# A change to a kernel

A Trainium2 kernel in Tile. Each change is traced through the code before it is run; then its result is given, and at the end why.

## The inputs

From the reference program:

~~~python
D_MODEL = 2048
BATCH = 1
SEQ = 256
DEPTH = 1
D_FF = 5632
FFN_RES_SCALE = 0.5
FOURIER_WIDTH = D_MODEL // 2
FOURIER_GROUPS = 4
FOURIER_GROUP_DIM = FOURIER_WIDTH // FOURIER_GROUPS
LRU_WIDTH = D_MODEL // 2
LRU_HEADS = 8
LRU_HEAD_DIM = LRU_WIDTH // LRU_HEADS
LRU_C = 8.0
N_DIRECTIONS = 2
CONV_WIDTH = 4
CONV_PAD_LEFT = 2
CONV_PAD_RIGHT = CONV_WIDTH - 1 - CONV_PAD_LEFT
N_BRANCHES = 2
IN_WIDTH = FOURIER_WIDTH + 2 * LRU_WIDTH + N_BRANCHES * D_MODEL
RMS_EPS = 1e-6
kernel_name = 'hybrid_fnet_rglru_macaron_encoder'
_drawn_inputs = setup_inputs
def setup_inputs(seed: int = 0) -> dict:
    key = jax.random.key(seed)
    ks = jax.random.split(key, 24)
    L, D, F = DEPTH, D_MODEL, D_FF
    H, Hd = LRU_HEADS, LRU_HEAD_DIM
    def nrm(k, shape, fan_in):
        return jax.random.normal(k, shape, jnp.float32) * (fan_in ** -0.5)
    def gain(k, shape):
        return 1.0 + 0.01 * jax.random.normal(k, shape, jnp.float32)
    def bias(k, shape):
        return 0.01 * jax.random.normal(k, shape, jnp.float32)
    a_c = jax.random.uniform(ks[14], (L, N_DIRECTIONS, H, Hd), jnp.float32, 0.9, 0.999)
    s_lam = a_c ** (1.0 / LRU_C)
    lru_lambda = jnp.log(s_lam) - jnp.log1p(-s_lam)
    return {
        'x': jax.random.normal(ks[0], (BATCH, SEQ, D), jnp.float32),
        'ffn1_norm': gain(ks[1], (L, D)),
        'ffn1_w_gate': nrm(ks[2], (L, D, F), D),
        'ffn1_w_up': nrm(ks[3], (L, D, F), D),
        'ffn1_w_down': nrm(ks[4], (L, F, D), F),
        'mix_norm': gain(ks[5], (L, D)),
        'w_in': nrm(ks[6], (L, D, IN_WIDTH), D),
        'b_gates': bias(ks[7], (L, N_BRANCHES, D)),
        'conv_w': nrm(ks[8], (L, CONV_WIDTH, LRU_WIDTH), CONV_WIDTH),
        'conv_b': bias(ks[9], (L, LRU_WIDTH)),
        'lru_wa': nrm(ks[10], (L, N_DIRECTIONS, H, Hd, Hd), Hd),
        'lru_ba': bias(ks[11], (L, N_DIRECTIONS, H, Hd)),
        'lru_wx': nrm(ks[12], (L, N_DIRECTIONS, H, Hd, Hd), Hd),
        'lru_bx': bias(ks[13], (L, N_DIRECTIONS, H, Hd)),
        'lru_lambda': lru_lambda,
        'proj_a': nrm(ks[15], (L, FOURIER_WIDTH, D), FOURIER_WIDTH),
        'proj_b': nrm(ks[16], (L, LRU_WIDTH, D), LRU_WIDTH),
        'w_out': nrm(ks[17], (L, D, D), D),
        'ffn2_norm': gain(ks[18], (L, D)),
        'ffn2_w_gate': nrm(ks[19], (L, D, F), D),
        'ffn2_w_up': nrm(ks[20], (L, D, F), D),
        'ffn2_w_down': nrm(ks[21], (L, F, D), F),
        'final_norm': gain(ks[22], (D,)),
    }
def setup_inputs(seed=0):
    import zlib
    import numpy as np
    out = dict(_drawn_inputs(seed))
    spreads = {}
    factors = {'ffn1_norm': 8.0,
     'mix_norm': 23.437,
     'b_gates': 46.238,
     'lru_ba': 64.0,
     'lru_bx': 53.038,
     'ffn2_norm': 63.893,
     'final_norm': 32.016,
     'conv_b': 8.0}
    for name, (base, spread) in spreads.items():
        noise = np.random.default_rng([zlib.crc32(name.encode()), seed]).standard_normal(out[name].shape)
        drawn = base * np.exp(spread * noise) if base else spread * noise
        out[name] = __import__('jax').numpy.asarray(drawn.astype(out[name].dtype))
    for name, factor in factors.items():
        out[name] = (out[name] * factor).astype(out[name].dtype)
    return out
~~~

## The kernel

This version passes the check below.

~~~python
from contextlib import ExitStack
import concourse.bass as bass
import concourse.tile as tile
from concourse import mybir
from concourse._compat import with_exitstack
F32 = mybir.dt.float32
F32R = mybir.dt.float32r
AF = mybir.ActivationFunctionType
ALU = mybir.AluOpType
P = 128
T = 256
D = 2048
F = 5632
KD = D // P
KF = F // P
NH = 8
EPS = 1e-6
CH = 16
PC = 8
C_G1, C_GM, C_G2, C_GF = 0, 16, 32, 48
C_BG = 64
C_CW = 96
C_CB = 128
C_BA = 136
C_BX = 152
C_LAM = 168
NPAR = 184
@with_exitstack
def encoder_kernel(ctx: ExitStack, tc, xT, par, tab, gu1, dn1, win, gates_w, proj, wout, gu2, dn2, outT):
    nc = tc.nc
    ACT, DVE = nc.scalar, nc.vector
    const = ctx.enter_context(tc.tile_pool(name="const", bufs=1))
    wraw = ctx.enter_context(tc.tile_pool(name="wraw", bufs=3))
    wspl = ctx.enter_context(tc.tile_pool(name="wspl", bufs=4))
    unit = ctx.enter_context(tc.tile_pool(name="unit", bufs=30))
    work = ctx.enter_context(tc.tile_pool(name="work", bufs=2))
    psum = ctx.enter_context(tc.tile_pool(name="psum", bufs=4, space=bass.MemoryType.PSUM))
    x = const.tile([P, KD, T], F32, name="x")
    pr = const.tile([P, NPAR], F32, name="pr")
    nc.scalar.dma_start(pr, par)
    ones = const.tile([P, P], F32, name="ones")
    DVE.memset(ones, 1.0)
    def unit_tile(dt, shape=(P, 2, 512), name="u"):
        return unit.tile(list(shape), dt, tag="u", name=name)
    def new_ps():
        return psum.tile([P, 2, 512], F32, tag="ps", name="ps")
    def col(c):
        return pr[:, c:c + 1]
    streams = [("gu1", gu1), ("dn1", dn1), ("win", win), ("gates", gates_w), ("proj", proj), ("wout", wout),
               ("gu2", gu2), ("dn2", dn2)]
    chunks, first_piece = [], {}
    for nm, ap in streams:
        first_piece[nm] = len(chunks) * (CH // PC)
        chunks += [ap[c] for c in range(ap.shape[0])]
    NPIECE = len(chunks) * (CH // PC)
    raws, pieces = {}, {}
    st = {"load": 0, "prep": 0}
    def load_upto(c):
        while st["load"] <= min(c, len(chunks) - 1):
            r = wraw.tile([P, CH * P], F32, tag="raw", name="raw")
            if st["load"] == 0:
                for h in range(CH // PC):
                    for j in range(2 * h, 2 * h + 2):
                        nc.scalar.dma_start(x[:, 4 * j:4 * j + 2, :], xT[:, 4 * j:4 * j + 2, :])
                        nc.scalar.dma_start(x[:, 4 * j + 2:4 * j + 4, :], xT[:, 4 * j + 2:4 * j + 4, :])
                    cs = slice(h * PC * P, (h + 1) * PC * P)
                    nc.sync.dma_start(r[:, cs], chunks[0][:, cs])
            else:
                nc.sync.dma_start(r, chunks[st["load"]])
            raws[st["load"]] = r
            st["load"] += 1
    def prep_upto(q):
        while st["prep"] <= min(q, NPIECE - 1):
            i = st["prep"]
            c, h = divmod(i, CH // PC)
            load_upto(c + 2)
            src = raws[c][:, h * PC * P:(h + 1) * PC * P]
            hi = wspl.tile([P, PC * P], F32R, tag="whi", name="whi")
            lo = wspl.tile([P, PC * P], F32R, tag="wlo", name="wlo")
            ACT.copy(hi, src)
            DVE.tensor_tensor(lo, src, hi.bitcast(F32), ALU.subtract)
            pieces[i] = (hi, lo)
            if h == CH // PC - 1:
                del raws[c]
            st["prep"] += 1
    LOOK = 2
    def run_stream(nm, ops, tile0=0):
        base = first_piece[nm] + tile0 // PC
        for q0 in range(0, len(ops), PC):
            q = base + q0 // PC
            prep_upto(q + LOOK)
            hi, lo = pieces.pop(q)
            group = ops[q0:q0 + PC]
            for t, (o, mv, first, last, done) in enumerate(group):
                nc.tensor.matmul(o[:, 0:512], lhsT=hi[:, t * P:(t + 1) * P], rhs=mv(0, 512), start=first, stop=False)
            for t, (o, mv, first, last, done) in enumerate(group):
                nc.tensor.matmul(o[:, 0:256], lhsT=lo[:, t * P:(t + 1) * P], rhs=mv(0, 256), start=False, stop=last)
            for (o, mv, first, last, done) in group:
                if done is not None:
                    done()
    class Pair:
        def __init__(self):
            self.ps = None
        def side(self, i):
            def get():
                if self.ps is None:
                    self.ps = new_ps()
                return self.ps[:, i, :]
            return get
    class Lazy:
        def __init__(self, get):
            self.get, self.v = get, None
        def __getitem__(self, k):
            if self.v is None:
                self.v = self.get()
            return self.v[k]
    def pair_ops(movs0, movs1, done, cut=None):
        pair = Pair()
        sides = [(Lazy(pair.side(0)), movs0), (Lazy(pair.side(1)), movs1)]
        n = len(movs0)
        cut = cut or n
        ops = []
        for k0, k1 in ((0, cut), (cut, n)):
            for i, (o, movs) in enumerate(sides):
                for k in range(k0, k1):
                    ops.append((o, movs[k], k == 0, k == n - 1,
                                (lambda: done(pair.ps)) if i == 1 and k == n - 1 else None))
        return ops
    def mov(tile_, i):
        return lambda a, b: tile_[:, i, a:b]
    def gather(ps, scale=None, name="t"):
        s = work.tile([P, 2, T], F32, tag="s", name="s")
        ACT.copy(s, ps[:, :, 256:512])
        t = work.tile([P, 2, T], F32, tag="t", name=name, bufs=3)
        DVE.tensor_tensor(t, ps[:, :, 0:256], s, ALU.add)
        return t
    def times_r(out, t, R):
        DVE.tensor_tensor(out, t, R.unsqueeze(1).to_broadcast([P, 2, T]), ALU.mult)
    def split_to(src, hi, lo):
        ACT.copy(hi, src)
        DVE.tensor_tensor(lo, src, hi.bitcast(F32), ALU.subtract)
    def gain_split(j, cg, mt):
        for i in range(2):
            k = 2 * j + i
            ACT.activation(mt[:, i, 0:256], x[:, k, :], AF.Copy, scale=col(cg + k))
            DVE.scalar_tensor_tensor(mt[:, i, 256:512], x[:, k, :], col(cg + k),
                                     mt[:, i, 0:256].bitcast(F32), ALU.mult, ALU.subtract)
    def sq_acc(j, acc):
        sq = acc if j == 0 else work.tile([P, 2, T], F32, tag="sq", name="sq", bufs=1)
        ACT.activation(sq, x[:, 2 * j:2 * j + 2, :], AF.Square)
        if j:
            DVE.tensor_tensor(acc, acc, sq, ALU.add)
    def rms_scale(acc):
        ps = new_ps()
        for i in range(2):
            nc.tensor.matmul(ps[:, 0, 0:256], lhsT=ones, rhs=acc[:, i, :], start=i == 0, stop=i == 1)
        ss = work.tile([P, 2, T], F32, tag="s", name="ss")
        ms, sd = ss[:, 0, :], ss[:, 1, :]
        DVE.tensor_scalar(ms, ps[:, 0, 0:256], 1.0 / D, EPS, ALU.mult, ALU.add)
        ACT.activation(sd, ms, AF.Sqrt)
        ye = work.tile([P, 2, T], F32, tag="t", name="ye", bufs=3)
        y, e = ye[:, 0, :], ye[:, 1, :]
        DVE.reciprocal(y, sd)
        DVE.tensor_tensor(e, ms, y, ALU.mult)
        DVE.tensor_tensor(e, e, y, ALU.mult)
        DVE.tensor_scalar(e, e, -0.5, 1.5, ALU.mult, ALU.add)
        R = work.tile([P, T], F32, tag="R", name="R")
        DVE.tensor_tensor(R, y, e, ALU.mult)
        return R
    def new_acc():
        return work.tile([P, 2, T], F32, tag="acc", name="acc")
    def ffn(gu_nm, dn_nm, m, R_get, after):
        G = []
        ops = []
        def gate_up(f):
            def done(ps):
                R = R_get()
                t = gather(ps)
                times_r(t, t, R)
                sl = work.tile([P, T], F32, tag="sl", name="sl")
                ACT.activation(sl, t[:, 0, :], AF.Silu)
                g = work.tile([P, T], F32, tag="g", name="g")
                DVE.tensor_tensor(g, sl, t[:, 1, :], ALU.mult)
                if f % 2 == 0:
                    G.append(unit_tile(F32R, name="G"))
                split_to(g, G[f // 2][:, f % 2, 0:256], G[f // 2][:, f % 2, 256:512])
            movs = [mov(m[k // 2], k % 2) for k in range(KD)]
            return pair_ops(movs, movs, done, KD // 2)
        for f in range(KF):
            ops += gate_up(f)
        run_stream(gu_nm, ops)
        ops = []
        for j in range(KD // 2):
            movs = [mov(G[k // 2], k % 2) for k in range(KF)]
            def done(ps, j=j):
                residual(ps, j, 0.5)
                after(j)
            ops += pair_ops(movs, movs, done)
        run_stream(dn_nm, ops)
    def residual(ps, j, scale):
        xs = x[:, 2 * j:2 * j + 2, :]
        s = work.tile([P, 2, T], F32, tag="s", name="s")
        ACT.activation(s, ps[:, :, 256:512], AF.Copy, scale=scale)
        DVE.tensor_tensor(s, s, xs, ALU.add)
        DVE.scalar_tensor_tensor(xs, ps[:, :, 0:256], scale, s, ALU.mult, ALU.add)
    class Norm:
        def __init__(self, cg):
            self.cg, self.m, self.R, self.acc = cg, [], None, None
        def moving(self, j):
            mt = unit_tile(F32R, name="m")
            gain_split(j, self.cg, mt)
            self.m.append(mt)
        def square(self, j):
            if j == 0:
                self.acc = new_acc()
            sq_acc(j, self.acc)
        def tile_ready(self, j):
            self.moving(j)
            self.square(j)
        def scale(self):
            if self.R is None:
                self.R = rms_scale(self.acc)
            return self.R
    sp8 = const.tile([P, 16], F32, name="sp8")
    nsp8 = const.tile([P, 16], F32, name="nsp8")
    def tables():
        t1h, t1l, tch, tsh = (unit_tile(F32R, name=n) for n in ("t1h", "t1l", "tch", "tsh"))
        tb = unit_tile(F32, name="tb")
        nc.scalar.dma_start(tb, tab)
        ACT.copy(t1h[:, :, 0:256], tb[:, :, 0:256])
        ACT.activation(t1h[:, :, 256:512], tb[:, :, 256:512], AF.Copy, scale=-1.0)
        DVE.tensor_tensor(t1l[:, :, 0:256], tb[:, :, 0:256], t1h[:, :, 0:256].bitcast(F32), ALU.subtract)
        DVE.scalar_tensor_tensor(t1l[:, :, 256:512], tb[:, :, 256:512], -1.0,
                                 t1h[:, :, 256:512].bitcast(F32), ALU.mult, ALU.subtract)
        for src, dst in ((tb[:, :, 0:256], tch), (tb[:, :, 256:512], tsh)):
            split_to(src, dst[:, :, 0:256], dst[:, :, 256:512])
        return t1h, t1l, tch, tsh
    def decay():
        lam = pr[:, C_LAM:C_LAM + 16]
        ab = work.tile([P, 16], F32, tag="sm1", name="ab", bufs=1)
        ACT.activation(ab, lam, AF.Abs)
        ex = work.tile([P, 16], F32, tag="sm2", name="ex", bufs=1)
        ACT.activation(ex, ab, AF.Exp, scale=-1.0)
        dn = work.tile([P, 16], F32, tag="sm3", name="dn", bufs=1)
        DVE.tensor_scalar(dn, ex, 2.0, None, ALU.add)
        DVE.reciprocal(dn, dn)
        z = work.tile([P, 16], F32, tag="sm4", name="z", bufs=1)
        DVE.tensor_tensor(z, ex, dn, ALU.mult)
        z2 = work.tile([P, 16], F32, tag="sm5", name="z2", bufs=1)
        DVE.tensor_tensor(z2, z, z, ALU.mult)
        acc = work.tile([P, 16], F32, tag="sm6", name="pacc", bufs=1)
        DVE.memset(acc, 2.0 / 19)
        for n in range(17, 0, -2):
            DVE.tensor_tensor(acc, acc, z2, ALU.mult)
            DVE.tensor_scalar(acc, acc, 2.0 / n, None, ALU.add)
        DVE.tensor_tensor(acc, acc, z, ALU.mult)
        mx = work.tile([P, 16], F32, tag="sm7", name="mx", bufs=1)
        DVE.tensor_scalar(mx, lam, -1.0, 0.0, ALU.mult, ALU.max)
        DVE.tensor_tensor(mx, mx, acc, ALU.add)
        DVE.tensor_scalar(sp8, mx, 8.0, None, ALU.mult)
        DVE.tensor_scalar(nsp8, mx, -8.0, None, ALU.mult)
    def mix(nm, after):
        m, R_get = nm.m, nm.scale
        movs = [mov(m[k // 2], k % 2) for k in range(KD)]
        zhl, v, vhl, gl, gates, yhl = [], [], [], [], [], []
        def win_pairs(n, done):
            ops = []
            for j in range(n):
                ops += pair_ops(movs, movs, lambda ps, j=j: done(j, ps), KD // 2)
            return ops
        def rec_done(j, ps):
            R = R_get()
            t = gather(ps)
            zp = work.tile([P, 2, 260], F32, tag="zp", name="zp", bufs=1)
            DVE.memset(zp[:, :, 0:2], 0.0)
            DVE.memset(zp[:, :, 258:260], 0.0)
            times_r(zp[:, :, 2:258], t, R)
            if j % 2 == 0:
                v.append(unit_tile(F32, (P, 4, T), name="v"))
            vt = v[j // 2]
            vh = unit_tile(F32R, name="vh")
            for i in range(2):
                h = 2 * j + i
                o = vt[:, 2 * (j % 2) + i, :]
                w = [col(C_CW + 4 * h + k) for k in range(4)]
                ACT.activation(o, zp[:, i, 0:256], AF.Identity, scale=w[0], bias=col(C_CB + h))
                for k in range(1, 4):
                    DVE.scalar_tensor_tensor(o, zp[:, i, k:k + 256], w[k], o, ALU.mult, ALU.add)
            vs = vt[:, 2 * (j % 2):2 * (j % 2) + 2, :]
            split_to(vs, vh[:, :, 0:256], vh[:, :, 256:512])
            vhl.append(vh)
        def four_done(j, ps):
            t = gather(ps)
            times_r(t, t, R_get())
            zt = unit_tile(F32R, name="zt")
            split_to(t, zt[:, :, 0:256], zt[:, :, 256:512])
            zhl.append(zt)
        def gelu_done(j, ps):
            t = gather(ps)
            times_r(t, t, R_get())
            if j % 2 == 0:
                gl.append(unit_tile(F32, (P, 4, T), name="gl"))
            ACT.activation(gl[j // 2][:, 2 * (j % 2):2 * (j % 2) + 2, :], t, AF.Gelu_apprx_tanh)
        def gate_done(d, ps):
            t = gather(ps)
            times_r(t, t, R_get())
            if d % 2 == 0:
                gates.append(unit_tile(F32, (P, 4, T), name="gt"))
            for b in range(2):
                ACT.activation(gates[d // 2][:, 2 * (d % 2) + b, :], t[:, b, :], AF.Sigmoid, bias=col(C_BG + 16 * b + d))
        ahl = []
        def dft_channels(g):
            zt = zhl[g]
            ps = new_ps()
            for b in range(2):
                seq = [(t1h, 0), (t1l, 0), (t1h, 1)]
                n = 0
                for k in range(2):
                    for tabl, lo in seq:
                        nc.tensor.matmul(ps[:, b, :], lhsT=zt[:, k, 256 * lo + b * P:256 * lo + (b + 1) * P],
                                         rhs=tabl[:, k, :], start=n == 0, stop=n == 5)
                        n += 1
            ah = unit_tile(F32R, name="ah")
            al = unit_tile(F32R, name="al")
            split_to(ps, ah, al)
            ahl.append((ah, al))
        def dft_tokens(g):
            ah, al = ahl[g]
            po = new_ps()
            for b in range(2):
                n = 0
                for k in range(2):
                    for half, tabl in ((0, tch), (1, tsh)):
                        c0 = 256 * half + b * P
                        nc.tensor.matmul(po[:, b, :], lhsT=ah[:, k, c0:c0 + P], rhs=tabl[:, k, :], start=n == 0, stop=False)
                        nc.tensor.matmul(po[:, b, 0:256], lhsT=al[:, k, c0:c0 + P], rhs=tabl[:, k, 0:256],
                                         start=False, stop=n == 3)
                        n += 1
            t = gather(po)
            yt = unit_tile(F32R, name="ya")
            split_to(t, yt[:, :, 0:256], yt[:, :, 256:512])
            yhl.append(yt)
        def gelu_dft_done(j, ps):
            gelu_done(j, ps)
            if j < 3:
                dft_channels(j + 1)
            dft_tokens(j)
        ri, us, yb = {}, {}, []
        def lru_gate_done(h, which, ps):
            t = gather(ps)
            if (which, h // 2) not in ri:
                ri[which, h // 2] = unit_tile(F32, (P, 2, 2, T), name="ri")
            o = ri[which, h // 2]
            for d in range(2):
                ACT.activation(o[:, h % 2, d, :], t[:, d, :], AF.Sigmoid, bias=col((C_BA, C_BX)[which] + 2 * h + d))
        def lru_tanh(c):
            for p in (2 * c, 2 * c + 1):
                u = us[p] = unit_tile(F32, (P, 2, 2, T), name="uu")
                for i in range(2):
                    h = 2 * p + i
                    for d in range(2):
                        ACT.activation(u[:, i, d, :], ri[0, p][:, i, d, :], AF.Tanh, scale=sp8[:, 2 * h + d:2 * h + d + 1])
        def lru_exp(c):
            for p in (2 * c, 2 * c + 1):
                r = ri[0, p]
                for i in range(2):
                    h = 2 * p + i
                    for d in range(2):
                        ACT.activation(r[:, i, d, :], r[:, i, d, :], AF.Exp, scale=nsp8[:, 2 * h + d:2 * h + d + 1])
        def lru_root(c):
            for p in (2 * c, 2 * c + 1):
                a, u, ig = (z.rearrange("p a b t -> p (a b t)") for z in (ri[0, p], us[p], ri[1, p]))
                q = unit_tile(F32, (P, 4 * T), name="q")
                DVE.tensor_tensor(q, a, a, ALU.mult)
                DVE.scalar_tensor_tensor(u, q, 1.0, u, ALU.add, ALU.mult)
                ACT.activation(u, u, AF.Sqrt)
                DVE.tensor_tensor(u, u, ig, ALU.mult)
        def lru_scan(p):
            a, u = ri[0, p], us[p]
            vv = v[p // 2][:, 2 * (p % 2):2 * (p % 2) + 2, :]
            DVE.tensor_tensor(u, u, vv.unsqueeze(2).to_broadcast([P, 2, 2, T]), ALU.mult)
            for i in range(2):
                DVE.tensor_tensor_scan(u[:, i, 0, :], a[:, i, 0, :], u[:, i, 0, :], 0.0, ALU.mult, ALU.add)
                DVE.tensor_tensor_scan(u[:, i, 1, ::-1], a[:, i, 1, ::-1], u[:, i, 1, ::-1], 0.0, ALU.mult, ALU.add)
            y = work.tile([P, 2, T], F32, tag="t", name="yr", bufs=3)
            DVE.tensor_tensor(y, u[:, :, 0, :], u[:, :, 1, :], ALU.add)
            DVE.tensor_tensor(y, y, gl[p // 2][:, 2 * (p % 2):2 * (p % 2) + 2, :], ALU.mult)
            yt = unit_tile(F32R, name="yb")
            split_to(y, yt[:, :, 0:256], yt[:, :, 256:512])
            yb.append(yt)
        after_gate = {4: [(lru_tanh, 0)], 5: [(lru_exp, 0)], 6: [(lru_root, 0)], 7: [(lru_scan, 0)], 8: [(lru_scan, 1)],
                      9: [(lru_tanh, 1)], 10: [(lru_exp, 1)], 11: [(lru_root, 1)], 12: [(lru_scan, 2)], 13: [(lru_scan, 3)]}
        def gate_lru_done(d, ps):
            gate_done(d, ps)
            for f, arg in after_gate.get(d, ()):
                f(arg)
        run_stream("win", win_pairs(4, four_done) + win_pairs(4, rec_done), 0)
        t1h, t1l, tch, tsh = tables()
        dft_channels(0)
        run_stream("win", win_pairs(4, gelu_dft_done), 256)
        ops = []
        for d in range(KD):
            ops += pair_ops(movs, movs, lambda ps, d=d: gate_lru_done(d, ps), KD // 2)
            if d < NH:
                mv = [mov(vhl[d // 2], d % 2)]
                for which in range(2):
                    ops += pair_ops(mv, mv, lambda ps, h=d, which=which: lru_gate_done(h, which, ps))
        run_stream("gates", ops)
        mg = []
        ops = []
        for d in range(KD):
            def done(ps, d=d):
                t = gather(ps)
                DVE.tensor_tensor(t, t, gates[d // 2][:, 2 * (d % 2):2 * (d % 2) + 2, :], ALU.mult)
                g = work.tile([P, T], F32, tag="g", name="mgd")
                DVE.tensor_tensor(g, t[:, 0, :], t[:, 1, :], ALU.add)
                if d % 2 == 0:
                    mg.append(unit_tile(F32R, name="mg"))
                split_to(g, mg[d // 2][:, d % 2, 0:256], mg[d // 2][:, d % 2, 256:512])
            ops += pair_ops([mov(yhl[k // 2], k % 2) for k in range(8)], [mov(yb[k // 2], k % 2) for k in range(8)], done)
        run_stream("proj", ops)
        ops = []
        for j in range(KD // 2):
            def done(ps, j=j):
                residual(ps, j, 1.0)
                after(j)
            mvs = [mov(mg[k // 2], k % 2) for k in range(KD)]
            ops += pair_ops(mvs, mvs, done, KD // 2)
        run_stream("wout", ops)
    n1 = Norm(C_G1)
    load_upto(2)
    for j in range(KD // 2):
        n1.moving(j)
        if j % 4 == 0:
            prep_upto(j // 4)
    for j in range(KD // 2):
        n1.square(j)
    decay()
    nm = Norm(C_GM)
    ffn("gu1", "dn1", n1.m, n1.scale, nm.tile_ready)
    n2 = Norm(C_G2)
    mix(nm, n2.tile_ready)
    acc = new_acc()
    ffn("gu2", "dn2", n2.m, n2.scale, lambda j: sq_acc(j, acc))
    R = rms_scale(acc)
    for j in range(KD // 2):
        o = work.tile([P, 2, T], F32, tag="t", name="o", bufs=3)
        for i in range(2):
            k = 2 * j + i
            DVE.scalar_tensor_tensor(o[:, i, :], x[:, k, :], col(C_GF + k), R, ALU.mult, ALU.mult)
        nc.sync.dma_start(outT[:, 2 * j:2 * j + 2, :], o)
def kernel(**inputs):
    import numpy as np
    import concourse.bacc as bacc
    from concourse.bass_utils import run_bass_kernel_spmd
    a = {k: np.asarray(v) for k, v in inputs.items()}
    def tiles(w):
        k, n = w.shape
        return w.reshape(k // P, P, n // P, P).transpose(2, 0, 1, 3)
    def chunked(t):
        t = t.reshape(-1, P, P)
        return np.ascontiguousarray(t.reshape(-1, CH, P, P).transpose(0, 2, 1, 3).reshape(-1, P, CH * P))
    def per_part(v):
        return v.reshape(-1, P).T
    def pairs(t):
        t = t.reshape(-1, 2, 2, KD // 2, P, P)
        return t.transpose(0, 2, 1, 3, 4, 5).reshape(-1, P, P)
    def gate_up(n):
        return chunked(pairs(np.stack([tiles(a[n + "_w_gate"][0]), tiles(a[n + "_w_up"][0])], axis=1)))
    w = a["w_in"][0]
    four, rec, gelu, gts = (tiles(z) for z in np.split(w, [1024, 2048, 3072], axis=1))
    win = chunked(np.concatenate([pairs(four), pairs(rec), pairs(gelu)], axis=0))
    gts = pairs(np.stack([gts[:16], gts[16:]], axis=1)).reshape(16, 32, P, P)
    wa = a["lru_wa"][0].transpose(1, 0, 2, 3)
    wx = a["lru_wx"][0].transpose(1, 0, 2, 3)
    lru = np.concatenate([wa, wx], axis=1)
    gates = chunked(np.concatenate([np.concatenate([gts[:NH], lru], axis=1).reshape(-1, P, P),
                                    gts[NH:].reshape(-1, P, P)], axis=0))
    proj = chunked(np.stack([tiles(a["proj_a"][0]), tiles(a["proj_b"][0])], axis=1))
    cw = a["conv_w"][0].reshape(4, NH, P).transpose(2, 1, 0).reshape(P, 32)
    def heads(v):
        return v[0].reshape(2, NH, P).transpose(2, 1, 0).reshape(P, 16)
    par = np.concatenate([
        per_part(a["ffn1_norm"][0]), per_part(a["mix_norm"][0]), per_part(a["ffn2_norm"][0]), per_part(a["final_norm"]),
        per_part(a["b_gates"][0]), cw, per_part(a["conv_b"][0]),
        heads(a["lru_ba"]), heads(a["lru_bx"]), heads(a["lru_lambda"]),
    ], axis=1)
    n = np.arange(256)
    ang = 2.0 * np.pi * ((n[:, None] * n[None, :]) % 256) / 256.0
    tab = np.concatenate([np.cos(ang), np.sin(ang)], axis=1) / 16.0
    tab = tab.astype(np.float32).reshape(2, P, 512).transpose(1, 0, 2)
    xT = a["x"][0].T.reshape(KD, P, T).transpose(1, 0, 2)
    arrays = {
        "xT": xT, "par": par, "tab": tab,
        "gu1": gate_up("ffn1"), "dn1": chunked(tiles(a["ffn1_w_down"][0])),
        "win": win, "gates_w": gates, "proj": proj, "wout": chunked(pairs(tiles(a["w_out"][0]))),
        "gu2": gate_up("ffn2"), "dn2": chunked(tiles(a["ffn2_w_down"][0])),
    }
    arrays = {k: np.ascontiguousarray(v) for k, v in arrays.items()}
    nc = bacc.Bacc("TRN2", target_bir_lowering=False, num_devices=1, dynamic_dma_scratch_size=1024)
    args = [nc.dram_tensor(k, v.shape, mybir.dt.from_np(v.dtype), kind="ExternalInput").ap() for k, v in arrays.items()]
    out = nc.dram_tensor("outT", (P, KD, T), F32, kind="ExternalOutput").ap()
    with tile.TileContext(nc) as tc:
        encoder_kernel(tc, *args, out)
    r = run_bass_kernel_spmd(nc, [arrays], core_ids=[0])
    got = r.results[0]["outT"]
    return np.ascontiguousarray(got.transpose(2, 1, 0).reshape(1, T, D))
~~~

## The check

Each version is built for the chip and then run in the instruction-level simulator with its race detector on. The run must end, and the outputs must be finite and agree with the reference within bounds. A version can fail by a data race, a semaphore race, a deadlock, NaN or inf, wrong values, a read of memory that it has not written, or a refusal by the build. The simulator fills memory that was never written with NaN and refuses most reads of bytes that still belong to an earlier tile. Tile gives a tile its slot at its first write; tiles of one tag take their slots in the order in which the code first writes them, while other ready work may be reordered; a deadlock over slots is found when the kernel is built.

## Change 1, to the kernel above

~~~diff
--- before.py
+++ after.py
@@ -17,6 +17,8 @@
 EPS = 1e-6
 CH = 16
 PC = 8
+GROUPS1 = [(3, 4)] + [(1, 8)] * 41
+GROUPS2 = [(1, 8)] * 44
 C_G1, C_GM, C_G2, C_GF = 0, 16, 32, 48
 C_BG = 64
 C_CW = 96
@@ -37,9 +39,11 @@
     psum = ctx.enter_context(tc.tile_pool(name="psum", bufs=4, space=bass.MemoryType.PSUM))
     x = const.tile([P, KD, T], F32, name="x")
     pr = const.tile([P, NPAR], F32, name="pr")
-    nc.scalar.dma_start(pr, par)
     ones = const.tile([P, P], F32, name="ones")
     DVE.memset(ones, 1.0)
+    sp8 = const.tile([P, 16], F32, name="sp8")
+    nsp8 = const.tile([P, 16], F32, name="nsp8")
+    ACT.copy(sp8, ones[:, 0:16])
     def unit_tile(dt, shape=(P, 2, 512), name="u"):
         return unit.tile(list(shape), dt, tag="u", name=name)
     def new_ps():
@@ -59,12 +63,16 @@
         while st["load"] <= min(c, len(chunks) - 1):
             r = wraw.tile([P, CH * P], F32, tag="raw", name="raw")
             if st["load"] == 0:
-                for h in range(CH // PC):
-                    for j in range(2 * h, 2 * h + 2):
-                        nc.scalar.dma_start(x[:, 4 * j:4 * j + 2, :], xT[:, 4 * j:4 * j + 2, :])
-                        nc.scalar.dma_start(x[:, 4 * j + 2:4 * j + 4, :], xT[:, 4 * j + 2:4 * j + 4, :])
-                    cs = slice(h * PC * P, (h + 1) * PC * P)
-                    nc.sync.dma_start(r[:, cs], chunks[0][:, cs])
+                nc.sync.dma_start(x[:, 0:2, :], xT[:, 0:2, :])
+                nc.sync.dma_start(pr, par)
+                nc.sync.dma_start(r[:, 0:4 * P], chunks[0][:, 0:4 * P])
+                nc.sync.dma_start(x[:, 2:4, :], xT[:, 2:4, :])
+                nc.sync.dma_start(r[:, 4 * P:8 * P], chunks[0][:, 4 * P:8 * P])
+                nc.sync.dma_start(r[:, 8 * P:16 * P], chunks[0][:, 8 * P:16 * P])
+            elif st["load"] <= 3:
+                c = st["load"]
+                nc.sync.dma_start(r, chunks[c])
+                nc.sync.dma_start(x[:, 4 * c:4 * c + 4, :], xT[:, 4 * c:4 * c + 4, :])
             else:
                 nc.sync.dma_start(r, chunks[st["load"]])
             raws[st["load"]] = r
@@ -77,27 +85,34 @@
             src = raws[c][:, h * PC * P:(h + 1) * PC * P]
             hi = wspl.tile([P, PC * P], F32R, tag="whi", name="whi")
             lo = wspl.tile([P, PC * P], F32R, tag="wlo", name="wlo")
-            ACT.copy(hi, src)
-            DVE.tensor_tensor(lo, src, hi.bitcast(F32), ALU.subtract)
+            for a, b in ((0, 4 * P), (4 * P, 8 * P)) if i == 0 else ((0, 8 * P),):
+                ACT.copy(hi[:, a:b], src[:, a:b])
+                DVE.tensor_tensor(lo[:, a:b], src[:, a:b], hi[:, a:b].bitcast(F32), ALU.subtract)
             pieces[i] = (hi, lo)
             if h == CH // PC - 1:
                 del raws[c]
             st["prep"] += 1
     LOOK = 2
-    def run_stream(nm, ops, tile0=0):
+    def run_stream(nm, ops, tile0=0, hooks={}):
         base = first_piece[nm] + tile0 // PC
         for q0 in range(0, len(ops), PC):
             q = base + q0 // PC
             prep_upto(q + LOOK)
+            hooks.get(q0 // PC, lambda: None)()
             hi, lo = pieces.pop(q)
             group = ops[q0:q0 + PC]
-            for t, (o, mv, first, last, done) in enumerate(group):
-                nc.tensor.matmul(o[:, 0:512], lhsT=hi[:, t * P:(t + 1) * P], rhs=mv(0, 512), start=first, stop=False)
-            for t, (o, mv, first, last, done) in enumerate(group):
+            for t, (o, mv, first, last, done, wide) in enumerate(group):
+                w = hi[:, t * P:(t + 1) * P]
+                if wide:
+                    nc.tensor.matmul(o[:, 0:512], lhsT=w, rhs=mv(0, 512), start=first, stop=False)
+                else:
+                    nc.tensor.matmul(o[:, 0:256], lhsT=w, rhs=mv(0, 256), start=first, stop=False)
+                    nc.tensor.matmul(o[:, 0:256], lhsT=w, rhs=mv(256, 512), start=False, stop=False)
+            for t, (o, mv, first, last, done, wide) in enumerate(group):
                 nc.tensor.matmul(o[:, 0:256], lhsT=lo[:, t * P:(t + 1) * P], rhs=mv(0, 256), start=False, stop=last)
-            for (o, mv, first, last, done) in group:
-                if done is not None:
-                    done()
+            for op in group:
+                if op[4] is not None:
+                    op[4]()
     class Pair:
         def __init__(self):
             self.ps = None
@@ -114,17 +129,20 @@
             if self.v is None:
                 self.v = self.get()
             return self.v[k]
-    def pair_ops(movs0, movs1, done, cut=None):
-        pair = Pair()
-        sides = [(Lazy(pair.side(0)), movs0), (Lazy(pair.side(1)), movs1)]
-        n = len(movs0)
+    def pair_ops(jobs, cut=None, wide=True):
+        n = len(jobs[0][0])
         cut = cut or n
+        sides = []
+        for m0, m1, done in jobs:
+            pair = Pair()
+            for i, movs in enumerate((m0, m1)):
+                last = (lambda done=done, pair=pair: done(pair.ps)) if i else None
+                sides.append((Lazy(pair.side(i)), movs, last))
         ops = []
-        for k0, k1 in ((0, cut), (cut, n)):
-            for i, (o, movs) in enumerate(sides):
-                for k in range(k0, k1):
-                    ops.append((o, movs[k], k == 0, k == n - 1,
-                                (lambda: done(pair.ps)) if i == 1 and k == n - 1 else None))
+        for k0 in range(0, n, cut):
+            for o, movs, done in sides:
+                for k in range(k0, k0 + cut):
+                    ops.append((o, movs[k], k == 0, k == n - 1, done if k == n - 1 else None, wide))
         return ops
     def mov(tile_, i):
         return lambda a, b: tile_[:, i, a:b]
@@ -169,7 +187,7 @@
         return R
     def new_acc():
         return work.tile([P, 2, T], F32, tag="acc", name="acc")
-    def ffn(gu_nm, dn_nm, m, R_get, after):
+    def ffn(gu_nm, dn_nm, m, R_get, after, groups, hooks={}):
         G = []
         ops = []
         def gate_up(f):
@@ -184,18 +202,20 @@
                 if f % 2 == 0:
                     G.append(unit_tile(F32R, name="G"))
                 split_to(g, G[f // 2][:, f % 2, 0:256], G[f // 2][:, f % 2, 256:512])
-            movs = [mov(m[k // 2], k % 2) for k in range(KD)]
-            return pair_ops(movs, movs, done, KD // 2)
-        for f in range(KF):
-            ops += gate_up(f)
-        run_stream(gu_nm, ops)
+            movs = [(lambda a, b, k=k: m[k // 2][:, k % 2, a:b]) for k in range(KD)]
+            return movs, movs, done
+        f = 0
+        for n, cut in groups:
+            ops += pair_ops([gate_up(f + i) for i in range(n)], cut)
+            f += n
+        run_stream(gu_nm, ops, 0, hooks)
         ops = []
         for j in range(KD // 2):
             movs = [mov(G[k // 2], k % 2) for k in range(KF)]
             def done(ps, j=j):
                 residual(ps, j, 0.5)
                 after(j)
-            ops += pair_ops(movs, movs, done)
+            ops += pair_ops([(movs, movs, done)])
         run_stream(dn_nm, ops)
     def residual(ps, j, scale):
         xs = x[:, 2 * j:2 * j + 2, :]
@@ -221,8 +241,6 @@
             if self.R is None:
                 self.R = rms_scale(self.acc)
             return self.R
-    sp8 = const.tile([P, 16], F32, name="sp8")
-    nsp8 = const.tile([P, 16], F32, name="nsp8")
     def tables():
         t1h, t1l, tch, tsh = (unit_tile(F32R, name=n) for n in ("t1h", "t1l", "tch", "tsh"))
         tb = unit_tile(F32, name="tb")
@@ -266,7 +284,7 @@
         def win_pairs(n, done):
             ops = []
             for j in range(n):
-                ops += pair_ops(movs, movs, lambda ps, j=j: done(j, ps), KD // 2)
+                ops += pair_ops([(movs, movs, lambda ps, j=j: done(j, ps))], KD // 2)
             return ops
         def rec_done(j, ps):
             R = R_get()
@@ -347,12 +365,11 @@
             dft_tokens(j)
         ri, us, yb = {}, {}, []
         def lru_gate_done(h, which, ps):
-            t = gather(ps)
             if (which, h // 2) not in ri:
                 ri[which, h // 2] = unit_tile(F32, (P, 2, 2, T), name="ri")
             o = ri[which, h // 2]
             for d in range(2):
-                ACT.activation(o[:, h % 2, d, :], t[:, d, :], AF.Sigmoid, bias=col((C_BA, C_BX)[which] + 2 * h + d))
+                ACT.activation(o[:, h % 2, d, :], ps[:, d, 0:256], AF.Sigmoid, bias=col((C_BA, C_BX)[which] + 2 * h + d))
         def lru_tanh(c):
             for p in (2 * c, 2 * c + 1):
                 u = us[p] = unit_tile(F32, (P, 2, 2, T), name="uu")
@@ -394,17 +411,18 @@
             gate_done(d, ps)
             for f, arg in after_gate.get(d, ()):
                 f(arg)
-        run_stream("win", win_pairs(4, four_done) + win_pairs(4, rec_done), 0)
+        run_stream("win", win_pairs(4, four_done), 0)
         t1h, t1l, tch, tsh = tables()
+        run_stream("win", win_pairs(4, rec_done), 128)
         dft_channels(0)
         run_stream("win", win_pairs(4, gelu_dft_done), 256)
         ops = []
         for d in range(KD):
-            ops += pair_ops(movs, movs, lambda ps, d=d: gate_lru_done(d, ps), KD // 2)
+            ops += pair_ops([(movs, movs, lambda ps, d=d: gate_lru_done(d, ps))], KD // 2)
             if d < NH:
                 mv = [mov(vhl[d // 2], d % 2)]
                 for which in range(2):
-                    ops += pair_ops(mv, mv, lambda ps, h=d, which=which: lru_gate_done(h, which, ps))
+                    ops += pair_ops([(mv, mv, lambda ps, h=d, which=which: lru_gate_done(h, which, ps))], wide=False)
         run_stream("gates", ops)
         mg = []
         ops = []
@@ -417,7 +435,7 @@
                 if d % 2 == 0:
                     mg.append(unit_tile(F32R, name="mg"))
                 split_to(g, mg[d // 2][:, d % 2, 0:256], mg[d // 2][:, d % 2, 256:512])
-            ops += pair_ops([mov(yhl[k // 2], k % 2) for k in range(8)], [mov(yb[k // 2], k % 2) for k in range(8)], done)
+            ops += pair_ops([([mov(yhl[k // 2], k % 2) for k in range(8)], [mov(yb[k // 2], k % 2) for k in range(8)], done)])
         run_stream("proj", ops)
         ops = []
         for j in range(KD // 2):
@@ -425,23 +443,23 @@
                 residual(ps, j, 1.0)
                 after(j)
             mvs = [mov(mg[k // 2], k % 2) for k in range(KD)]
-            ops += pair_ops(mvs, mvs, done, KD // 2)
+            ops += pair_ops([(mvs, mvs, done)], KD // 2)
         run_stream("wout", ops)
     n1 = Norm(C_G1)
     load_upto(2)
-    for j in range(KD // 2):
+    for j in range(3):
         n1.moving(j)
-        if j % 4 == 0:
-            prep_upto(j // 4)
-    for j in range(KD // 2):
-        n1.square(j)
-    decay()
+        prep_upto(j)
+    def each(f, js):
+        return lambda: [f(j) for j in js]
+    hooks = {0: each(n1.moving, [3]), 1: each(n1.moving, [4, 5]), 2: each(n1.moving, [6, 7]),
+             3: each(n1.square, range(4)), 4: each(n1.square, range(4, 8)), 5: n1.scale, 24: decay}
     nm = Norm(C_GM)
-    ffn("gu1", "dn1", n1.m, n1.scale, nm.tile_ready)
+    ffn("gu1", "dn1", n1.m, n1.scale, nm.tile_ready, GROUPS1, hooks)
     n2 = Norm(C_G2)
     mix(nm, n2.tile_ready)
     acc = new_acc()
-    ffn("gu2", "dn2", n2.m, n2.scale, lambda j: sq_acc(j, acc))
+    ffn("gu2", "dn2", n2.m, n2.scale, lambda j: sq_acc(j, acc), GROUPS2)
     R = rms_scale(acc)
     for j in range(KD // 2):
         o = work.tile([P, 2, T], F32, tag="t", name="o", bufs=3)
@@ -462,11 +480,16 @@
         return np.ascontiguousarray(t.reshape(-1, CH, P, P).transpose(0, 2, 1, 3).reshape(-1, P, CH * P))
     def per_part(v):
         return v.reshape(-1, P).T
-    def pairs(t):
-        t = t.reshape(-1, 2, 2, KD // 2, P, P)
-        return t.transpose(0, 2, 1, 3, 4, 5).reshape(-1, P, P)
-    def gate_up(n):
-        return chunked(pairs(np.stack([tiles(a[n + "_w_gate"][0]), tiles(a[n + "_w_up"][0])], axis=1)))
+    def pairs(t, groups=None):
+        t = t.reshape(-1, 2, KD, P, P)
+        out, f = [], 0
+        for n, cut in groups or [(1, KD // 2)] * len(t):
+            g = t[f:f + n].reshape(2 * n, KD // cut, cut, P, P)
+            out.append(g.transpose(1, 0, 2, 3, 4).reshape(-1, P, P))
+            f += n
+        return np.concatenate(out)
+    def gate_up(n, groups):
+        return chunked(pairs(np.stack([tiles(a[n + "_w_gate"][0]), tiles(a[n + "_w_up"][0])], axis=1), groups))
     w = a["w_in"][0]
     four, rec, gelu, gts = (tiles(z) for z in np.split(w, [1024, 2048, 3072], axis=1))
     win = chunked(np.concatenate([pairs(four), pairs(rec), pairs(gelu)], axis=0))
@@ -492,9 +515,9 @@
     xT = a["x"][0].T.reshape(KD, P, T).transpose(1, 0, 2)
     arrays = {
         "xT": xT, "par": par, "tab": tab,
-        "gu1": gate_up("ffn1"), "dn1": chunked(tiles(a["ffn1_w_down"][0])),
+        "gu1": gate_up("ffn1", GROUPS1), "dn1": chunked(tiles(a["ffn1_w_down"][0])),
         "win": win, "gates_w": gates, "proj": proj, "wout": chunked(pairs(tiles(a["w_out"][0]))),
-        "gu2": gate_up("ffn2"), "dn2": chunked(tiles(a["ffn2_w_down"][0])),
+        "gu2": gate_up("ffn2", GROUPS2), "dn2": chunked(tiles(a["ffn2_w_down"][0])),
     }
     arrays = {k: np.ascontiguousarray(v) for k, v in arrays.items()}
     nc = bacc.Bacc("TRN2", target_bir_lowering=False, num_devices=1, dynamic_dma_scratch_size=1024)
~~~

### Trace

1. Hunks in order.
- `GROUPS1`, `GROUPS2`: lists of (jobs, cut).
- `pr`'s DMA leaves this spot; `sp8`/`nsp8` (const pool) are created earlier, with `ACT.copy(sp8, ones[:, 0:16])`.
- `load_upto`: `x`, `pr` and chunk 0 go through `nc.sync` in pieces; chunks 1 to 3 each bring four rows of `x`, with `c = st["load"]`.
- `prep_upto`: piece 0 is split in halves (tags whi, wlo).
- `run_stream`: hooks, a six-field op, a narrow path.
- `pair_ops`: takes jobs; several PSUM pairs can be open.
- `ffn`: groups, hooks, late-bound movers.
- `lru_gate_done`: no gather, reads `ps[:, d, 0:256]` directly.
- `mix`: the win stream is split; `tables()` moves before rec.
- Driver: moving, square, scale and decay become hooks.
- Host: `pairs(t, groups)`.

2. `c = st["load"]` overwrites the parameter that the `while` tests. Does a load go missing? `load_upto(2)`: load 0 leaves c=2; load 1 sets c=1, the counter becomes 2, and 2 <= 1 is false, so it exits after chunks 0 and 1. Next, `n1.moving(0)` needs x[0:2] and pr, both issued. `prep_upto(0)` calls `load_upto(2)`: 2 <= 2, so chunk 2 and x[8:12] load, then it exits. `prep_upto(1)` loads nothing. `prep_upto(2)` has i=2, c=1, and calls `load_upto(3)`: chunk 3 and x[12:16]. From 4 on the else branch leaves c alone, and each call advances by at most one anyway. The early exit costs one delayed load and skips none.

3. Are all bytes of `x` and chunk 0 written before their readers? The x slices 0:2, 2:4, 4:8, 8:12, 12:16 cover KD=16. Chunk 0: 0:4P, 4P:8P, 8P:16P cover 2048 columns. moving(1) reads x[2:4], moving(2) x[4:6], hook 0 x[6:8], hook 1 x[8:12], hook 2 x[12:16]; each load was traced earlier in code. `pr` is issued inside the first `load_upto(2)`, before any `col`. `ones` is memset before the copy to sp8, and `decay` at hook 24 overwrites sp8 and nsp8 long before `lru_tanh`/`lru_exp`.

4. Could the sync queue lock itself? Chunk 3's tile needs chunk 0's raw slot (3 bufs), and x[12:16] comes after it in code. Chunk 0's readers are the splits of pieces 0 and 1, which need only earlier DMAs and whi/wlo slots 0 and 1 of 4. They precede every read of x[12:16] in code. Chunk 4 (at q=2, i=4) needs chunk 1's splits, pieces 2 and 3, which were emitted by q=1. Piece 4 needs whi slot 0, freed by piece 0's matmuls, which need m[0], m[1]. No cycle appears.

5. Group (3,4): n=16, cut=4, six sides, so 4 rounds × 24 = 96 ops = 12 pieces. Piece 0 is pair 0 (both sides, k 0..3), piece 1 pair 1, piece 2 pair 2; pieces 3 to 5 use k 4..7, 6 to 8 k 8..11, 9 to 11 k 12..15. Do the movers exist? `m[k // 2]` is evaluated at the call: piece 0 needs m[0], m[1]; piece 3 needs m[2], m[3], the latter from hook 0; piece 6 m[4], m[5] from hook 1; piece 9 m[6], m[7] from hook 2. Each is appended earlier.

6. PSUM slots: each pair is 4 KiB, two banks; 4 bufs fill the eight banks. Pairs 0 to 2 are open when hook 5 runs `rms_scale`, which takes the fourth. Squares 0..7 are emitted in hooks 3 and 4, so `self.acc` is set and complete. The next pair, f=3 at piece 12, takes a slot after the rms read; pair 0 is drained at piece 9, pair 1 at 10, pair 2 at 11, all earlier in code. Each done finds R already cached. Four slots exactly suffice.

7. Open accumulation groups: the Trainium skill's PSUM page says a `first_mm` clears written bits over the whole bank and quadrants it touches, so two open groups that both use `first_mm` may not share a bank and quadrant. Here `ps[:, i, :]` is 512 fp32, one bank per side, and six sides sit in six banks. `start=first` holds only at k == 0, ahead of that side's lo matmuls. The partial sums survive across rounds.

8. Narrow path: for lru, n=1, so `o[:, 0:256]` gets hi·mv(0,256) with start, then hi·mv(256,512) added, then lo·mv(0,256) with stop. That is the same three products that gather added. Columns 256:512 are unwritten, and the changed `lru_gate_done` reads only 0:256. An ACT read of PSUM into SBUF with a [P,1] SBUF bias is legal. All three matmuls share TensorE; the page says matmuls complete in program order, so accumulation order holds. Tile orders ACT behind the last.

9. Do weights line up with ops? Host: `t[f:f+n].reshape(2n, KD//cut, cut, P, P).transpose(1,0,2,3,4)` gives round, side, k, with side = 2·job + i; `pair_ops` iterates k0, sides, k. The same. Counts: 96 + 41·32 = 1408 tiles = 88 chunks, and 3+41 = 44 = KF. Default `(1, 8)` on each of win's three parts gives 4 groups of 32; gts 16 groups, reshaped to (16,32); wout 8. The `dn` (n=44) and proj (n=8) calls use cut = n, so side 0 then side 1, matching plain `tiles` order.

10. Closures: `lambda done=done, pair=pair` binds per job; `gate_up(f + i)` binds its own f. Done order is f = 0, 1, 2 at pieces 9, 10, 11, so G[0] is appended at 0, reused at 1, G[1] at 2. All six fields are unpacked in both loops and `op[4]` is done. Gates stream: 36 ops per d below 8; group 32..39 holds lru, lru and gate 1's head, three pairs; group 64..71 gate 1's tail plus two lru: within four.

11. Unit slots: n1.m fills 8 (the last at hook 2) before the first G at piece 9; G adds 22, total 30. In mix, with tables first: at most 8 m + 4 zt + 5 table tiles + 2 v + 4 vh = 23 at the end of rec. The set live afterwards is unchanged. The split at tile0=128 gives piece offset 16 = 4·32/8; 256 gives 32. t1h and the rest are assigned before `dft_channels(0)`.

12. Work tags: hook 5 takes "s", "t" and "R" once; no gather is open then, as no done has run before piece 9. `decay` uses its single-buffer sm tags once. Splitting piece 0 writes disjoint halves of hi and lo, 0:4P and 4P:8P, both before its matmuls read.

13. Weighing: nothing found breaks. The shadowed `c` is the ugliest line, closed by `prep_upto(0)` calling `load_upto(c + 2)`. The riskiest new access is the fourth PSUM slot taken by `rms_scale` while three pairs stay open, closed by `bufs=4` and the drain of pair 0 at piece 9 before piece 12. The forecast is a pass.

Verdict before the run: it passes the check (chance of passing: 90 in 100).

### Result

The version passed the check.

## Why change 1 passed

A near version deadlocked:

~~~text
DeadlockException: Deadlock detected!
Tile zp_7007 (needed by I-7008, InstMemset from kernel.py::292) is waiting for a slot of tag 'zp' (without tag= or offset=, a tile's tag is its name) of pool 'work' (bufs=1); all of that tag's slots are held by zp_6902.
Tile ps_482 (needed by I-483, InstMatmult from kernel.py::173) is waiting for a slot of tag 'ps' (without tag= or offset=, a tile's tag is its name) of pool 'psum' (bufs=4); all of that tag's slots are held by ps_210, ps_231, ps_254, ps_275.
[cut]
~~~

From that version to this one:

~~~diff
--- before.py
+++ after.py
@@ -18,5 +18,5 @@
 CH = 16
 PC = 8
-GROUPS1 = [(4, 4)] + [(1, 8)] * 40
+GROUPS1 = [(3, 4)] + [(1, 8)] * 41
 GROUPS2 = [(1, 8)] * 44
 C_G1, C_GM, C_G2, C_GF = 0, 16, 32, 48
@@ -94,9 +94,10 @@
             st["prep"] += 1
     LOOK = 2
-    def run_stream(nm, ops, tile0=0):
+    def run_stream(nm, ops, tile0=0, hooks={}):
         base = first_piece[nm] + tile0 // PC
         for q0 in range(0, len(ops), PC):
             q = base + q0 // PC
             prep_upto(q + LOOK)
+            hooks.get(q0 // PC, lambda: None)()
             hi, lo = pieces.pop(q)
             group = ops[q0:q0 + PC]
@@ -187,5 +188,5 @@
     def new_acc():
         return work.tile([P, 2, T], F32, tag="acc", name="acc")
-    def ffn(gu_nm, dn_nm, m, R_get, after, groups):
+    def ffn(gu_nm, dn_nm, m, R_get, after, groups, hooks={}):
         G = []
         ops = []
@@ -202,5 +203,5 @@
                     G.append(unit_tile(F32R, name="G"))
                 split_to(g, G[f // 2][:, f % 2, 0:256], G[f // 2][:, f % 2, 256:512])
-            movs = [mov(m[k // 2], k % 2) for k in range(KD)]
+            movs = [(lambda a, b, k=k: m[k // 2][:, k % 2, a:b]) for k in range(KD)]
             return movs, movs, done
         f = 0
@@ -208,5 +209,5 @@
             ops += pair_ops([gate_up(f + i) for i in range(n)], cut)
             f += n
-        run_stream(gu_nm, ops)
+        run_stream(gu_nm, ops, 0, hooks)
         ops = []
         for j in range(KD // 2):
@@ -447,13 +448,13 @@
     n1 = Norm(C_G1)
     load_upto(2)
-    for j in range(KD // 2):
+    for j in range(3):
         n1.moving(j)
-        if j < 2:
-            prep_upto(j)
-    for j in range(KD // 2):
-        n1.square(j)
-    decay()
+        prep_upto(j)
+    def each(f, js):
+        return lambda: [f(j) for j in js]
+    hooks = {0: each(n1.moving, [3]), 1: each(n1.moving, [4, 5]), 2: each(n1.moving, [6, 7]),
+             3: each(n1.square, range(4)), 4: each(n1.square, range(4, 8)), 5: n1.scale, 24: decay}
     nm = Norm(C_GM)
-    ffn("gu1", "dn1", n1.m, n1.scale, nm.tile_ready, GROUPS1)
+    ffn("gu1", "dn1", n1.m, n1.scale, nm.tile_ready, GROUPS1, hooks)
     n2 = Norm(C_G2)
     mix(nm, n2.tile_ready)
~~~

The closest risk is PSUM slots while the first group is open. `(3, 4)` opens three pairs at pieces 0 to 2. `5: n1.scale` then calls `rms_scale`, whose `new_ps()` takes the fourth of `bufs=4`. Pairs 0 to 2 are drained at pieces 9, 10 and 11, and f=3 asks for a slot at piece 12. So every request finds a slot.

The near version had `(4, 4)` and no hook. Four pairs filled all four slots, and pair 0's `done` came at piece 12. It runs `R = R_get()` before `t = gather(ps)`, so the first `rms_scale` asked for a fifth slot. The message fits: `ps_482` waits while `ps_210`, `ps_231`, `ps_254` and `ps_275` hold all four. The message places the waiting matmul at `kernel.py::173`; counted from the hunk headers, that line of the near version is the `nc.tensor.matmul` in `rms_scale`, so `ps_482` is the RMS tile.

Why pair 0 could not drain first is not in the printed part of the message; the likely reason follows from the slot rule: `ss` and gather's `s` share tag "s", `ss` is written first in code, and it waits on that PSUM tile. The `zp` line is likely a downstream effect.

The rule comes from the check's text (slot at first write, one tag in code order) and the code's `bufs=4`. By count, hook 5 with `(4, 4)` would still meet four open pairs (not run), so the group size decides.

On a chip. No chip run of this version is shown, and a pass in the simulator leaves that open.

The trace in hindsight. Step 6 decided it: three open pairs plus the RMS tile use four slots, and the drains at pieces 9 to 11 precede piece 12. Recounted: 3·2·16 = 96 ops, 12 pieces; 96 + 41·32 = 1408 tiles, 88 chunks; 8 + 22 = 30 unit tiles; at most 8 + 4 + 5 + 2 + 4 = 23 at the end of rec; 36 ops per gate round below d = 8.

Step 6 did not mention the tag "s" order that turns a missing slot into a cycle; it was not needed for a pass. The result settles, for the build and simulator, the shadowed `c` of step 2 and the late-bound movers of step 5. No step rested on left-out lines.

To carry over. When a change keeps several accumulators open at once, count them together with any PSUM tile of the same tag that a completion callback requests before it reads its own accumulator, and compare the sum with that tag's `bufs`.
